# A change to a kernel

A Trainium2 kernel in raw Bass. Each change is traced through the code before it is run; then its result is given, and at the end why.

## The inputs

From the reference program:

~~~python
D_MODEL = 1024
BATCH = 1
SEQ = 256
DEPTH = 4
N_MIXERS = 3
HEAD_DIM = 64
PLE_DIM = 256
D_FF = 4 * D_MODEL
NORM_EPS = 1e-6
NEG_INF = -1e30
Q_BLOCK = 128
REL_BUCKETS = 32
REL_MAX_DIST = 128
REL_HEADS = D_MODEL // HEAD_DIM
DA_HEADS = D_MODEL // (2 * HEAD_DIM)
DA_IN = 3 * D_MODEL
NSA_HEADS = D_MODEL // HEAD_DIM
NSA_KV_GROUPS = 4
NSA_GROUP_SIZE = NSA_HEADS // NSA_KV_GROUPS
NSA_CMP_LEN = 32
NSA_CMP_STRIDE = 16
NSA_CMP_HIDDEN = 256
NSA_SEL_LEN = 64
NSA_TOP_N = 16
NSA_WINDOW = 512
NSA_Q_CHUNK = 64
NSA_FORCE_SCORE = 1e4
NSA_KV_DIM = NSA_KV_GROUPS * HEAD_DIM
NSA_IN = NSA_HEADS * HEAD_DIM + 6 * NSA_KV_DIM + 3 * NSA_HEADS
FOX_HEADS = D_MODEL // HEAD_DIM
FOX_IN = 3 * D_MODEL + FOX_HEADS
N_DA = (DEPTH + 2) // 3
N_NSA = (DEPTH + 1) // 3
N_FOX = DEPTH // 3
DEPTH_2 = 2
D_FF_2 = 2816
SSD_EXPAND = 2
SSD_D_INNER = SSD_EXPAND * D_MODEL
SSD_HEAD_DIM = 64
SSD_HEADS = SSD_D_INNER // SSD_HEAD_DIM
SSD_GROUPS = 4
SSD_HPG = SSD_HEADS // SSD_GROUPS
def setup_inputs(seed=0):
    out = dict(first_inputs(seed))
    for name, value in second_inputs(seed + 1).items():
        if name != "x":
            out[name + "_2"] = value
    return out
def setup_inputs(seed=0):
    import zlib
    import numpy as np
    out = dict(_drawn_inputs(seed))
    spreads = {}
    factors = {'da_subln': 2.905,
     'ln_ffn1_2': 8.0,
     'ln_mix_2': 7.162,
     'conv_b_2': 30.361,
     'd_skip_2': 28.112,
     'ssd_norm_2': 39.371,
     'q_lora_norm_2': 8.0,
     'kv_lora_norm_2': 8.0,
     'q_norm_2': 8.0,
     'k_norm_2': 8.0,
     'ln_ffn2_2': 8.0}
    for name, (base, spread) in spreads.items():
        noise = np.random.default_rng([zlib.crc32(name.encode()), seed]).standard_normal(out[name].shape)
        drawn = base * np.exp(spread * noise) if base else spread * noise
        out[name] = __import__('jax').numpy.asarray(drawn.astype(out[name].dtype))
    for name, factor in factors.items():
        out[name] = (out[name] * factor).astype(out[name].dtype)
    return out
~~~

## The kernel

This version passes the check below. Parts that the changes do not touch are left out, as marked.

~~~python
import math
from contextlib import ExitStack, contextmanager
import numpy as np
import concourse.bass as bass
from concourse import mybir
from concourse.alu_op_type import AluOpType as ALU
F32 = mybir.dt.float32
F32R = mybir.dt.float32r
I32 = mybir.dt.int32
ACT = mybir.ActivationFunctionType
AX = mybir.AxisListType
P = 128
D = 1024
S = 256
NT = S // P
DC = D // P
# ... lines 17 to 19 left out
NS = 4
BLK = 2048
# ... lines 22 to 32 left out
        self.eng, self.n, self.per, self.i, self.last = eng, {}, {}, None, None
        self.m = 0
    def adds(self, s, k=1):
        self.n[s] = self.n.get(s, 0) + k
        self.last = s
        return k
    def skip(self, s, k=1):
        self.n[s] = self.n.get(s, 0) + k
    def sofar(self, s, back=0):
        v = self.n.get(s, 0) - back
        if self.i is not None and self.per.get(s, 0):
            return self.i * self.per[s] + v
        return v
    def next(self, s, k=1):
        self.skip(s, k)
        return self.sofar(s)
# ... lines 49 to 111 left out
def build(nc, d, out, stop=None):
    ctx = ExitStack()
    with ctx:
        sb = lambda n, s, dt=F32: ctx.enter_context(nc.sbuf_tensor(n, s, dt))
        sem = lambda n: ctx.enter_context(nc.semaphore(n))
        raw = sb("raw", [P, NS, BLK])
# ... lines 118 to 122 left out
        ah, al = ahl[:, :, 0, :], ahl[:, :, 1, :]
        ar = sb("ar", [P, 14336])
        ar_r = sb("ar_r", [P, 4096], F32R)
        ident = sb("ident", [P, P])
# ... lines 127 to 133 left out
        ps = ctx.enter_context(nc.psum_tensor("ps", [P, 8, 512], F32))
# ... lines 135 to 139 left out
        s_mm = sem("s_mm")
        s_md = sem("s_md")
# ... lines 142 to 144 left out
        s_gd = sem("s_gd")
# ... lines 146 to 150 left out
        s_d = sem("s_d")
# ... lines 152 to 162 left out
        s_oh = sem("s_oh")
        s_ol = sem("s_ol")
        s_hr = sem("s_hr")
        s_hs = sem("s_hs")
        s_hh = sem("s_hh")
        s_hl = sem("s_hl")
        s_tg = sem("s_tg")
        s_pt0 = sem("s_pt0")
        s_pth = sem("s_pth")
        s_ptl = sem("s_ptl")
        s_sg = sem("s_sg")
        s_x = sem("s_x")
# ... lines 175 to 181 left out
        s_pt = sem("s_pt")
        s_pc = sem("s_pc")
# ... lines 184 to 190 stand in the diff
        s_wo = sem("s_wo")
        s_small = sem("s_small")
# ... lines 193 to 216 left out
        s_yq = sem("s_yq")
        s_dn = sem("s_dn")
        s_yt = sem("s_yt")
        s_yh = sem("s_yh")
        s_yd = sem("s_yd")
        s_yk = sem("s_yk")
        s_ywa = sem("s_ywa")
        s_ywd = sem("s_ywd")
# ... lines 225 to 255 left out
        def view(t, at, shape):
            n = math.prod(shape[1:])
            v = t[:, at:at + n]
            if len(shape) == 2:
                return v
            names = "abcd"[:len(shape) - 1]
            return v.rearrange(f"p ({' '.join(names)}) -> p {' '.join(names)}", **{c: s for c, s in zip(names[1:], shape[2:])})
        qk = view(ar, 0, [P, DC, 2, S])
        vv = view(ar, 4096, [P, NT, D])
        bias = view(ar, 6144, [P, H64, S])
# ... lines 266 to 268 left out
        orow = yT[:, :, :].rearrange("p c t -> p (c t)").rearrange("p (q n) -> p q n", q=NT)
        rr = view(ar, 13312, [P, 2, 2, S])
        hh = view(ar_r, 0, [P, 4, 2, S])
        hl = view(ar_r, 2048, [P, 4, 2, S])
# ... lines 273 to 281 stand in the diff
            return t[:, slot, 0:kc * cols].rearrange("p (k n) -> p k n", n=cols)
# ... lines 283 to 289 stand in the diff
            if n >= NS:
# ... lines 291 to 297 stand in the diff
            src = w.rearrange("(k p) n -> p k n", p=P)
            load(E, [(v[:, 0:half, :], src[:, 0:half, :]), (v[:, half:, :], src[:, half:, :])], cols * kc)
        def sp_wide(E, w, cols, kc=DC):
            for k in range(0, kc, BLK // cols):
                sp_cols(E, w[k * P:(k + BLK // cols) * P, :], cols, BLK // cols)
# ... lines 303 to 311 stand in the diff
            for u in range(3):
                strip(u)
            for u in range(n):
                sp_cols(E, w2[S * u:S * u + S, :], D, 2)
                if u + 3 < n:
                    strip(u + 3)
        def sp_glu(E, w13, w2, between=None):
# ... lines 319 to 329 left out
        def act_hi(E):
# ... lines 331 to 334 left out
            if n >= NS:
                E.eng.wait_ge(*read[n - NS])
            slot = n % NS
            E.eng.wait_ge(s_raw[slot], landed[n])
            nc.scalar.activation(wh[:, slot, 0:sizes[n]], raw[:, slot, 0:sizes[n]], ACT.Copy).then_inc(s_hi, E.adds(s_hi))
        def dve_lo(E):
# ... lines 341 to 346 left out
            nc.vector.tensor_tensor(wl[:, slot, 0:sizes[n]], raw[:, slot, 0:sizes[n]], wh[:, slot, 0:sizes[n]].bitcast(F32), ALU.subtract).then_inc(s_lo, E.adds(s_lo))
        def pe_block(E, cols, kc):
            n = E.m
            E.m += 1
            E.eng.wait_ge(s_lo, n + 1)
            return n, wv(wh, n % NS, cols, kc), wv(wl, n % NS, cols, kc)
        def ends(E, n, last, s):
            last.then_inc(s, E.adds(s))
            read[n] = (s, E.n[s])
        def mm3(o, wa, wb, xa, xb, start, stop):
            nc.tensor.matmul(o, wa, xa, start=start, stop=False)
            nc.tensor.matmul(o, wa, xb, start=False, stop=False)
            return nc.tensor.matmul(o, wb, xa, start=False, stop=stop)
        def pe_T(E, xa, xb, b0, s, cols=S, kc=DC, k0=0, first=True, final=True, width=S, between=None):
# ... lines 361 to 373 left out
        def pe_freeing(E, b0, s):
            n, a, b = pe_block(E, S, DC)
            for k in range(DC):
                for m in range(2):
                    c = slice(m * P, (m + 1) * P)
                    last = mm3(bank(b0)[:, m, :], a[:, k, c], b[:, k, c], ah[:, k], al[:, k], k == 0 and m == 0, k == DC - 1 and m == 1)
# ... lines 380 to 386 stand in the diff
                def both(ks):
                    for k in ks:
                        last = nc.tensor.matmul(o, a[:, k, c], ahl[:, k].rearrange("p a t -> p (a t)"), start=k == 0, stop=k == DC - 1)
                    return last
# ... lines 391 to 398 stand in the diff
        def dve_halves(E, b0, dst):
            E.eng.wait_ge(s_md, E.next(s_md))
            nc.vector.tensor_copy(dst, ps[:, b0:b0 + 2, S:]).then_inc(s_d, E.adds(s_d))
# ... lines 402 to 421 stand in the diff
                n, a, b = pe_block(E, cols, kc)
                final = i == len(kcs) - 1
# ... lines 424 to 431 left out
        def act_copy(E, dsts, b0):
            for n, dst in enumerate(dsts):
                E.eng.wait_ge(s_mm, E.next(s_mm))
                nc.scalar.activation(dst, bank(b0 + n) if len(dst.shape) == 3 else ps[:, b0 + n, :], ACT.Copy).then_inc(s_ev, E.adds(s_ev))
                act_hi(E)
        def pe_sums(E, pair, pairs, b, at=0):
# ... lines 438 to 463 left out
        def act_square(E, pair, src, s=s_sq):
            nc.scalar.activation(sq[:, 2 * pair:2 * pair + 2, :], src, ACT.Square).then_inc(s, E.adds(s))
        def act_std(E, nch, b):
            E.eng.wait_ge(s_ss, E.next(s_ss))
            nc.scalar.activation(std, ps[:, b, S:S + 2], ACT.Sqrt, scale=1.0 / (nch * P), bias=epsc).then_inc(s_std, E.adds(s_std))
        epsc = sm[:, 612:613]
# ... lines 470 to 480 left out
        def act_normed(E, nch, b, oh, mid=0, hi=0):
# ... lines 482 to 489 left out
        def dve_normed(E, src, gcol, nch, b, oh, ol, mid=0, lo=0):
# ... lines 491 to 494 left out
            def low(c):
                E.eng.wait_ge(s_oh, E.next(s_oh))
                nc.vector.tensor_tensor(ol[:, c, :], tn[:, c, :], oh[:, c, :].bitcast(F32), ALU.subtract).then_inc(s_ol, E.adds(s_ol))
# ... lines 498 to 505 left out
        def act_scaled(E, gcol, squares=True, his=(), chunks=range(DC), freed=False):
            for c in chunks:
                if freed:
                    E.eng.wait_ge(s_fr, E.next(s_fr))
                if c in his:
                    for _ in range(his[c]):
                        act_hi(E)
                E.eng.wait_ge(s_x, E.next(s_x))
                if gcol is None:
                    nc.scalar.activation(ah[:, c, :], xT[:, c, :], ACT.Copy).then_inc(s_oh, E.adds(s_oh))
                else:
                    nc.scalar.activation(ah[:, c, :], xT[:, c, :], ACT.Copy, scale=gcol(c)).then_inc(s_oh, E.adds(s_oh))
                if squares and c % 2:
                    act_square(E, c // 2, xT[:, c - 1:c + 1, :], s_qd)
        def dve_scaled(E, gcol, c):
            E.eng.wait_ge(s_oh, E.next(s_oh))
            if gcol is None:
                nc.vector.tensor_tensor(al[:, c, :], xT[:, c, :], ah[:, c, :].bitcast(F32), ALU.subtract).then_inc(s_ol, E.adds(s_ol))
            else:
                nc.vector.scalar_tensor_tensor(out=al[:, c, :], in0=xT[:, c, :], scalar=gcol(c), in1=ah[:, c, :].bitcast(F32),
# ... lines 526 to 562 stand in the diff
                nc.vector.scalar_tensor_tensor(out=xT[:, c, :], in0=ps[:, 6 + c % 4 // 2, (c % 2) * S:(c % 2) * S + S], scalar=post(c), in1=xT[:, c, :],
                                               op0=ALU.mult, op1=ALU.add).then_inc(s_x, E.adds(s_x))
                if c:
                    dve_scaled(E, gcol, c - 1)
            dve_scaled(E, gcol, DC - 1)
            dve_lo(E)
        def pe_row_chunks(E, b):
            for c in (2 * b, 2 * b + 1):
                for q in range(NT):
# ... lines 572 to 584 stand in the diff
            if k in (1, 3):
                pe_row_chunks(E, 2 + k // 2)
        def pe_outs(E, late):
            for u in range(4):
                E.eng.wait_ge(s_ol, E.next(s_ol, 2))
                blk, a, b = pe_block(E, D, 2)
                for q in range(NT):
# ... lines 592 to 594 left out
                    for h in range(2):
                        for k in range(2):
                            w = slice(512 * h, 512 * h + 512)
                            last = mm3(ps[:, 4 + 2 * q + h, :], ah[:, 2 * u + k, t], al[:, 2 * u + k, t], a[:, k, w], b[:, k, w],
                                       u == 0 and k == 0, u == 3 and k == 1)
                        if u == 3 and (q, h) != (1, 1):
                            last.then_inc(s_mm, E.adds(s_mm))
# ... lines 602 to 607 stand in the diff
        def pe_down(E, u, n, s, after=None):
            E.eng.wait_ge(s_hl, E.next(s_hl))
            blk, a, b = pe_block(E, D, 2)
            for m in range(DC):
# ... lines 612 to 615 left out
                if m == DC - 1:
                    ends(E, blk, last, s if u == n - 1 else s_wd)
                elif u == n - 1 and m % 2:
# ... lines 619 to 625 stand in the diff
                t = slice(q * P, (q + 1) * P)
# ... lines 627 to 633 stand in the diff
            ends(E, blk, last, s if u == n - 1 else s_wd)
        def pe_mlp(E):
            back, hs0 = E.n.get(s_hr, 0), E.n.get(s_hs, 0)
            def h(u, between=None):
                if u == 3:
# ... lines 639 to 675 stand in the diff
            dve_rstd(E)
# ... lines 677 to 681 left out
            for u in range(2):
                E.eng.wait_ge(s_md, E.next(s_md))
                relu(u)
            for u in range(N_MLP):
                if u >= 2:
                    dve_halves(E, 2 - 2 * (u % 2), rr[:, u % 2])
                    relu(u)
                    dve_lo(E)
# ... lines 690 to 726 stand in the diff
            pe_freeing(E, 7, s_mm)
        def act_ple(E, gcol):
            act_hi(E)
            def gate(j):
                E.eng.wait_ge(s_mm, E.next(s_mm))
                nc.scalar.activation(sg[:, 2 * j:2 * j + 2, :], bank(4 + j), ACT.Tanh, scale=0.5).then_inc(s_sg, E.adds(s_sg))
# ... lines 733 to 738 left out
            act_scaled(E, gcol, chunks=range(0, 4), freed=True)
            gate(3)
            act_scaled(E, gcol, chunks=range(4, DC - 1), freed=True)
# ... lines 742 to 753 stand in the diff
            add(0)
# ... lines 755 to 780 left out
        def dve_fin(E):
            E.eng.wait_ge(s_xt, 4)
            for q, h, _ in ROWS:
                f = fin[:, q, 512 * h:512 * h + 512]
                E.eng.wait_ge(s_dn, E.next(s_dn))
                nc.vector.scalar_tensor_tensor(out=f, in0=ps[:, 4 + 2 * q + h, :], scalar=0.5, in1=f, op0=ALU.mult, op1=ALU.add).then_inc(s_fin, E.adds(s_fin))
        def sp_fin(E):
            rows = out[0].rearrange("(q p) n -> q p n", p=P)
            for i, (q, h, _) in enumerate(ROWS):
                E.eng.wait_ge(s_fin, i + 1)
                E.eng.dma_start(rows[q, :, 512 * h:512 * h + 512], fin[:, q, 512 * h:512 * h + 512]).then_inc(s_out, 16)
            E.eng.wait_ge(s_out, 16 * 4)
        def pe_glu(E, s_up, final=False):
            base, tgs, hs0 = E.n.get(s_hr, 0), E.n.get(s_tg, 0), E.n.get(s_hs, 0)
            def h(u, between=None):
                if u >= 2:
                    E.eng.wait_ge(s_hs, hs0 + 2 * u - 3)
                pe_wide(E, 2, s_md, between)
                if u >= 2:
                    E.eng.wait_ge(s_hs, hs0 + 2 * u - 2)
# ... lines 801 to 803 left out
                pe_wide(E, 0, s_md)
            def spread():
                pe_spread(E, 7, s_rs)
                if final:
                    pe_x_rows(E, 3)
            pe_pair(E, 0, s_md)
            pe_added_sums(E, 7)
            if final:
                for i in range(3):
                    pe_x_rows(E, i)
# ... lines 814 to 826 left out
            E.eng.wait_ge(s_ywa, E.next(s_ywa, 2))
            for b in range(4):
                if b == 2:
                    E.eng.wait_ge(s_ywd, E.next(s_ywd, 2))
# ... lines 831 to 835 left out
        def act_glu(E, final=False):
# ... lines 837 to 843 left out
            for u in range(N_GLU):
# ... lines 845 to 847 left out
                nc.scalar.activation(tg[:, u % 2], gr[:, u % 2], ACT.Tanh, scale=0.5).then_inc(s_hh, E.adds(s_hh))
# ... lines 849 to 895 left out
        def dve_added(E, scale, gcol=None, los=(0, 0, 0, 1), s=s_x, ready=s_md, b0=4):
# ... lines 897 to 919 left out
        def pe_strip(E, kind, b, m, blk, s=s_mm):
# ... lines 921 to 930 left out
        def act_strip(E, kind, i, b, rooted="k", hi=True):
# ... lines 932 to 961 left out
        def pe_attention_strips(E, score, value, wide, evicted, scd, rooted="k", tail=None):
# ... lines 963 to 1017 left out
        def act_attention(E, n, squares=False, strips=None, rooted="k", deep=16, tail=None, middle=None, first=None):
# ... lines 1019 to 1028 left out
            def square(j):
                E.eng.wait_ge(s_od, E.next(s_od))
                if E.seen(s_hn, 1):
                    E.eng.wait_ge(s_hn, E.sofar(s_hn, 1))
                for q in range(NT):
                    act = nc.scalar.activation(osq[:, j % 2, q, :], o4[:, q, j, :], ACT.Square, accum_out=hs[:, 8 * q + j:8 * q + j + 1])
                act.then_inc(s_hn, E.adds(s_hn))
# ... lines 1036 to 1062 left out
        def dve_attention(E, n, kind, table, wide=64, strips=None, deep=16, tail=None, middle=None):
            pt = E.n.get(s_pt, 0)
            def scaled(j):
                E.eng.wait_ge(s_sc, E.next(s_sc))
                if j >= 2:
                    E.eng.wait_ge(s_pt, pt + j - 1)
                for q, (a, b) in enumerate(COLS):
                    w = b - a
                    scale = 0.125 if kind == "fox" else r8[:, q:q + 1]
                    tab = bias[:, 2 * (j % 8):2 * (j % 8) + 2, S - w:] if table else mask[:, S - w:].unsqueeze(1).to_broadcast([P, 2, w])
                    op = nc.vector.scalar_tensor_tensor(out=scb[:, j % 2, :, a:b], in0=ps[:, 2 * (j % 2):2 * (j % 2) + 2, a:b], scalar=scale, in1=tab,
                                                        op0=ALU.mult, op1=ALU.add)
                op.then_inc(s_scd, E.adds(s_scd))
                E.eng.wait_ge(s_scd, E.sofar(s_scd))
                for q, (a, b) in enumerate(COLS):
                    op = nc.vector.tensor_reduce(nm[:, j % 2, :, q], scb[:, j % 2, :, a:b], AX.X, ALU.max, negate=True)
                op.then_inc(s_mx, E.adds(s_mx))
# ... lines 1080 to 1166 left out
        def act_turn(E, scale=1.0, oh=None, banks=range(4)):
# ... lines 1168 to 1174 left out
        def dve_turn(E, scale=1.0, oh=None, ol=None, banks=range(4)):
# ... lines 1176 to 1194 left out
        packs, at = [], 0
# ... lines 1196 to 1315 left out
        def dve_lam_end(E):
            E.eng.wait_ge(s_mixa, E.next(s_mixa, 2))
            for n, layer in enumerate(DA_L):
                nc.vector.tensor_scalar(lamn[:, n:n + 1], lsum[:, n, 1:2], lsum[:, n, 0:1], -LAM_INIT[layer], ALU.subtract, ALU.add).then_inc(s_d, E.adds(s_d))
                nc.vector.tensor_scalar(subl[:, n:n + 1], g2[:, n:n + 1], 1.0 - LAM_INIT[layer], None, ALU.mult).then_inc(s_d, E.adds(s_d))
        g1 = lambda layer, which: (lambda c: gT[:, (layer * 4 + which) * DC + c:(layer * 4 + which) * DC + c + 1])
        gg = lambda name, layer, n: (lambda c: g2[:, G2[name] + layer * n + c:G2[name] + layer * n + c + 1])
        def sp_qkv(E, w, between=None, narrow=None):
# ... lines 1324 to 1331 left out
        def pe_first(E, b, s=s_mm):
# ... lines 1333 to 1343 left out
            pe_strip(E, "v", b, 1, blk)
        def pe_da(E, layer):
# ... lines 1346 to 1351 stand in the diff
                pe_pair(E, 0, s_mm, s2=s_km)
            pe_value_strip(E, 6)
# ... lines 1354 to 1396 left out
        def act_subln(E, half):
            E.eng.wait_ge(s_hn, E.sofar(s_hn))
            h = h3[:, :, 4 * half:4 * half + 4]
            nc.scalar.activation(h, h, ACT.Sqrt, scale=1.0 / P, bias=epsc).then_inc(s_mixa, E.adds(s_mixa))
            E.skip(s_mix, 2)
        def dve_subln(E, half):
# ... lines 1403 to 1407 left out
            for b in (2 * half, 2 * half + 1):
                o, r = o4[:, :, 2 * b:2 * b + 2, :], h3[:, :, 2 * b:2 * b + 2]
# ... lines 1410 to 1418 stand in the diff
        fm = view(ar, 10496, [P, S])
        fn = view(ar, 10752, [P, S])
        fc = view(ar, 11008, [P, S])
        fsel = view(ar_r, 0, [P, 8, P])
        fcl = view(ar_r, 1024, [P, S])
# ... lines 1424 to 1430 stand in the diff
            E.eng.wait_ge(s_lo, n + 1)
            for k in range(kc):
                c = slice(k * cols, k * cols + P)
# ... lines 1434 to 1454 left out
        def act_forget(E):
# ... lines 1456 to 1459 left out
            nc.scalar.activation(fn[0:H64, :], fn[0:H64, :], ACT.Ln, bias=1.0).then_inc(s_mixa, E.adds(s_mixa))
# ... lines 1461 to 1526 left out
        def sp_nsa(E):
            w = d["nsa_w_in"][0]
            E.eng.wait_ge(s_x, 8)
# ... lines 1530 to 1538 left out
            for i in range(1, 4):
# ... lines 1540 to 1546 stand in the diff
            scd, e, pcs, od = (E.n.get(s, 0) for s in (s_scd, s_e, s_pc, s_od))
# ... lines 1548 to 1700 left out
        def act_nsa(E):
# ... lines 1702 to 1738 left out
            def between(j):
                if j in (0, 2, 4):
                    i = j // 2 + 1
                    E.eng.wait_ge(s_mm, E.next(s_mm))
                    nc.scalar.activation(qk[:, 2 * i:2 * i + 2, 0, :], bank(7), ACT.Copy).then_inc(s_ev, E.adds(s_ev))
                elif j == 1:
                    E.eng.wait_ge(s_gz, 1)
                    nc.scalar.activation(ge, gz, ACT.Exp, scale=-2.0 * math.sqrt(2.0 / math.pi)).then_inc(s_gx, 1)
                elif j == 5:
                    E.eng.wait_ge(s_kd, E.next(s_kd))
                    act_keys(E, 1, 7)
                elif j == 6:
                    E.eng.wait_ge(s_mm, E.next(s_mm))
                    act_values(E, vwin, 7)
                elif j == 9:
                    E.eng.wait_ge(s_cm, 1)
                    nc.scalar.activation(pc[:, :, :, 0:NCMP], pc[:, :, :, 0:NCMP], ACT.Exp).then_inc(s_cx, 1)
                elif j in (10, 13):
                    E.eng.wait_ge(s_ct, {10: 1, 13: 2}[j])
                    nc.scalar.activation(pcT, ps[:, 7, :].rearrange("p (g n) -> p g n", g=4), ACT.Copy).then_inc(s_cc, 1)
                if j < 7:
                    act_hi(E)
# ... lines 1761 to 1765 left out
        def dve_nsa(E):
# ... lines 1767 to 1773 left out
            for gp in range(2):
                src = ps[64 * gp:64 * gp + 64, 1, :].rearrange("p (g n a t) -> p g n a t", g=2, a=8, t=2)
                root = st[64 * gp:64 * gp + 64, :].rearrange("p (n a t) -> p n a t", a=8, t=2)
# ... lines 1777 to 1809 left out
            def between(j):
# ... lines 1811 to 1897 left out
        bh, bl = view(ar_r, 0, [P, DC, S]), view(ar_r, 2048, [P, DC, S])
# ... lines 1899 to 1980 left out
        def pe_ssd(E, layer):
            four, eight, dt = 4 * layer, 8 * layer, 9 * layer
# ... lines 1983 to 2132 left out
        def act_ssd(E, layer):
            four, eight, dt = 4 * layer, 8 * layer, 9 * layer
# ... lines 2135 to 2198 left out
            def square(g, q):
                E.eng.wait_ge(s_gt, eight + 2 * g + q + 1)
                nc.scalar.activation(zt[:, q, :], xs[:, q, g, :], ACT.Square, accum_out=ssum[:, q, g:g + 1]).then_inc(s_s2, 1)
# ... lines 2202 to 2271 left out
        def dve_ssd(E, layer):
            four, eight, dt = 4 * layer, 8 * layer, 9 * layer
# ... lines 2274 to 2431 left out
        def score_rope(j, c, q, a, b):
            lo = slice(64 * c, 64 * c + 64)
            return nc.tensor.matmul(ps[:, 2 * (j % 2) + c, a:b], qkr[lo, j, 0, q * P:(q + 1) * P], qkr[lo, j, 1, 0:b - a], start=False, stop=q == NT - 1)
# ... lines 2435 to 2440 stand in the diff
                for q in range(NT):
                    t = slice(q * P, (q + 1) * P)
# ... lines 2443 to 2460 left out
            E.eng.wait_ge(s_ol, E.next(s_ol, 4))
# ... lines 2462 to 2548 left out
            def last_bank(k):
                if k == 2:
                    E.eng.wait_ge(s_od, od + 4)
                    pe_turn_bank(E, 3, orow)
            gate(3, banks)
# ... lines 2554 to 2560 stand in the diff
            E.skip(s_gd, 4)
            pe_pair(E, 4, s_md, xa=bh, xb=bl)
            pe_T(E, bh, bl, 6, s_md)
            pe_T(E, bh, bl, 7, s_md)
        def act_mla(E, layer, gcol):
            kc, qc, eight = 5 * layer, 6 * layer, 8 * layer
# ... lines 2567 to 2580 left out
            nc.scalar.activation(kn[:, :, :], kn[:, :, :], ACT.Sqrt, scale=1.0 / 192, bias=epsc).then_inc(s_kc, 1)
            for b in range(4):
# ... lines 2583 to 2586 left out
                nc.scalar.activation(ge1[:, b % 2], bank(b) if b else gsum0[:, :, :], ACT.Tanh, scale=0.5).then_inc(s_sg, E.adds(s_sg))
# ... lines 2588 to 2592 left out
            for b in range(4):
                E.eng.wait_ge(s_tp, E.next(s_tp))
                nc.scalar.activation(qkn[:, 2 * b:2 * b + 2, 1, :], bank(4 + b), ACT.Copy, scale=gqk).then_inc(s_ev, E.adds(s_ev))
            E.eng.wait_ge(s_gd, eight + 4)
            for q in range(NT):
                E.eng.wait_ge(s_mm, E.next(s_mm))
                nc.scalar.activation(qrsq[:, q], ps[:, 2 + q, :].rearrange("p (h n) -> p h n", n=64), ACT.Square).then_inc(s_qc, 1)
# ... lines 2600 to 2720 left out
        def dve_mla(E, layer, gcol):
# ... lines 2722 to 2751 left out
            def scaled(j):
                E.eng.wait_ge(s_sc, E.next(s_sc))
                for c in range(2):
                    for q, (a, b) in enumerate(COLS):
                        k = 8 * q + 2 * j + c
                        op = nc.vector.scalar_tensor_tensor(out=scb[:, j % 2, c, a:b], in0=ps[:, 2 * (j % 2) + c, a:b], scalar=rq[:, k:k + 1], in1=mask[:, S - (b - a):],
                                                            op0=ALU.mult, op1=ALU.add)
                op.then_inc(s_scd, E.adds(s_scd))
                E.eng.wait_ge(s_scd, E.sofar(s_scd))
                for q, (a, b) in enumerate(COLS):
                    op = nc.vector.tensor_reduce(nm[:, j % 2, :, q], scb[:, j % 2, :, a:b], AX.X, ALU.max, negate=True)
                op.then_inc(s_mx, E.adds(s_mx))
# ... lines 2764 to 2794 left out
            def low(c):
                E.eng.wait_ge(s_oh, E.next(s_oh))
                nc.vector.tensor_tensor(bl[:, c, :], mg[:, c, :], bh[:, c, :].bitcast(F32), ALU.subtract).then_inc(s_ol, E.adds(s_ol))
            for b in range(4):
                g, m = ge2[b][:, :, :], mg[:, 2 * b:2 * b + 2, :]
                E.eng.wait_ge(s_md, E.next(s_md))
# ... lines 2801 to 2816 left out
        def act_mix(E):
            for b in range(4):
                E.eng.wait_ge(s_x, E.next(s_x, 2))
                act_square(E, b, xT[:, 2 * b:2 * b + 2, :])
            act_normed(E, DC, 0, ah, hi=1)
        def pe_second(E, layer):
            pe_glu(E, s_dn)
            pe_mix(E)
            pe_ssd(E, layer)
            pe_mla(E, layer)
            pe_glu(E, s_dn, layer + 1 == DEPTH2)
# ... lines 2828 to 2851 left out
        def _(eng):
            E = Track(eng)
            sp_first(E)
# ... lines 2855 to 2861 stand in the diff
                    sp_fox(E)
# ... lines 2863 to 2867 left out
        def _(eng):
# ... lines 2869 to 2876 left out
        def _(eng):
# ... lines 2878 to 2894 left out
        def _(eng):
# ... lines 2896 to 2899 left out
            for layer in range(DEPTH):
# ... lines 2901 to 2904 left out
                elif layer == 1:
# ... lines 2906 to 2912 stand in the diff
            for layer in range(DEPTH2):
                act_second(E, layer)
            if E.m != len(sizes):
                raise ValueError(f"{E.m} blocks rounded, {len(sizes)} loaded")
        @block.vector
        def _(eng):
# ... lines 2919 to 2921 left out
            for layer in range(DEPTH):
# ... lines 2923 to 2938 left out
                elif layer == 1:
# ... lines 2940 to 2946 stand in the diff
            for layer in range(DEPTH2):
                dve_second(E, layer)
            if E.m != len(sizes):
# ... lines 2950 to 2969 left out
~~~

## The check

Each version is built for the chip and then run in the instruction-level simulator with its race detector on. The run must end, and the outputs must be finite and agree with the reference within bounds. A version can fail by a data race, a semaphore race, a deadlock, NaN or inf, wrong values, a read of memory that it has not written, or a refusal by the build. The simulator fills memory that was never written with NaN and refuses most reads of bytes that still belong to an earlier tile.

## Change 1, to the kernel above

~~~diff
--- before.py
+++ after.py
@@ -184,7 +184,8 @@
         s_o = sem("s_o")
         s_od = sem("s_od")
         s_g = sem("s_g")
-        s_p = sem("s_p")
+        s_emb = sem("s_emb")
+        s_emv = sem("s_emv")
         s_out = sem("s_out")
         s_cin = sem("s_cin")
         s_xs = sem("s_xs")
@@ -273,9 +274,8 @@
         sq = view(ar, 0, [P, DC, S])
         tn = view(ar, 2048, [P, DC, S])
         sg = view(ar, 2048, [P, DC, S])
-        pT = view(ar_r, 0, [P, 2, S])
-        pTl = view(ar_r, 2048, [P, 2, S])
-        prow = view(ar, 4096, [P, NT, S])
+        pT, pTl = hh[:, 3], hl[:, 3]
+        emb = view(ar, 10240, [P, 4, S])
         std, r2 = view(sm, 608, [P, 2]), view(sm, 610, [P, 2])
         bank = lambda b: ps[:, b, :].rearrange("p (g t) -> p g t", g=2)
         def wv(t, slot, cols, kc):
@@ -283,7 +283,7 @@
         sizes = []
         landed = []
         read = {}
-        def load(E, parts, size):
+        def load(E, parts, size, least=P * 8):
             n = E.m
             E.m += 1
             slot = n % NS
@@ -291,7 +291,7 @@
                 E.eng.wait_ge(s_lo, n - NS + 1)
             for dst, src in parts:
                 E.eng.dma_start(dst, src).then_inc(s_raw[slot], E.adds(s_raw[slot], 16))
-            sizes.append(max(size, P * 8))
+            sizes.append(max(size, least))
             landed.append(E.n[s_raw[slot]])
         def sp_cols(E, w, cols, kc):
             v, half = wv(raw, E.m % NS, cols, kc), kc // 2
@@ -303,9 +303,14 @@
         def sp_strips(E, w):
             for a in range(0, w.shape[1], S):
                 sp_cols(E, w[:, a:a + S], S, w.shape[0] // P)
-        def sp_downs(E, w):
-            for a in range(0, w.shape[0], S):
-                sp_cols(E, w[a:a + S, :], D, 2)
+        def sp_outs(E, w, layer):
+            for u in range(4):
+                sp_cols(E, w[S * u:S * u + S, :], D, 2)
+                if u == 1:
+                    tokens = d["p"][layer, 0].rearrange("(q p) n -> p q n", p=P)
+                    v = wv(raw, E.m % NS, S, NT)
+                    load(E, [(v[:, q:q + 1, :], tokens[:, q:q + 1, :]) for q in range(NT)], NT * S, 0)
+            sp_cols(E, d["ple_w"][layer][:, 0:512], 512, 2)
         def sp_mlp(E, w1, w2):
             n = w1.shape[1] // S
             strip = lambda u: sp_cols(E, w1[:, S * u:S * u + S], S, DC)
@@ -380,7 +385,7 @@
                 if k < DC - 1:
                     last.then_inc(s_fr, E.adds(s_fr))
             ends(E, n, last, s)
-        def pe_wide(E, b0, s, between=None):
+        def pe_wide(E, b0, s, between=None, at=DC - 1):
             n, a, b = pe_block(E, S, DC)
             for m in range(2):
                 c, o = slice(m * P, (m + 1) * P), ps[:, b0 + m, :]
@@ -391,8 +396,8 @@
                 both(range(4))
                 for k in range(DC):
                     nc.tensor.matmul(o[:, 0:S], b[:, k, c], ah[:, k], start=False, stop=False)
-                if between is not None and m == 0:
-                    between()
+                    if between is not None and m == 0 and k == at:
+                        between()
                 last = both(range(4, DC))
                 if m:
                     ends(E, n, last, s)
@@ -402,20 +407,32 @@
             E.eng.wait_ge(s_d, E.sofar(s_d))
             nc.vector.tensor_tensor(dst, ps[:, b0:b0 + 2, 0:S], dst, ALU.add).then_inc(s_hs, E.adds(s_hs))
             E.eng.wait_ge(s_hs, E.sofar(s_hs))
-        def pe_pair(E, b0, s, after=None, xa=ah, xb=al, first=True, final=True, s2=None):
+        def pe_pair(E, b0, s, after=None, xa=ah, xb=al, first=True, final=True, s2=None, high=True):
             n0, a0, l0 = pe_block(E, S, DC)
             n1, a1, l1 = pe_block(E, S, DC)
+            four = [(j, m, n, a, b) for j, n, a, b in ((0, n0, a0, l0), (1, n1, a1, l1)) for m in range(2)]
             for k in range(DC):
-                E.eng.wait_ge(s_ol, E.next(s_ol))
-                for j, n, a, b in ((0, n0, a0, l0), (1, n1, a1, l1)):
-                    for m in range(2):
+                if k or not high:
+                    E.eng.wait_ge(s_ol, E.next(s_ol))
+                    for j, m, n, a, b in four:
                         c = slice(m * P, (m + 1) * P)
                         last = mm3(bank(b0 + j)[:, m, :], a[:, k, c], b[:, k, c], xa[:, k], xb[:, k],
                                    first and k == 0 and m == 0, final and k == DC - 1 and m == 1)
-                    if k == DC - 1:
-                        ends(E, n, last, s2 if j and s2 is not None else s)
+                        if k == DC - 1 and m:
+                            ends(E, n, last, s2 if j and s2 is not None else s)
+                else:
+                    E.eng.wait_ge(s_oh, E.sofar(s_oh) + 1)
+                    for j, m, n, a, b in four:
+                        c = slice(m * P, (m + 1) * P)
+                        nc.tensor.matmul(bank(b0 + j)[:, m, :], a[:, 0, c], xa[:, 0], start=first and m == 0, stop=False)
+                        nc.tensor.matmul(bank(b0 + j)[:, m, :], b[:, 0, c], xa[:, 0], start=False, stop=False)
+                    E.eng.wait_ge(s_ol, E.next(s_ol))
+                    for j, m, n, a, b in four:
+                        nc.tensor.matmul(bank(b0 + j)[:, m, :], a[:, 0, m * P:(m + 1) * P], xb[:, 0], start=False, stop=False)
                 if after is not None:
                     after(k)
+            if high:
+                E.skip(s_oh, DC)
         def pe_rows(E, xa, xb, out, s, cols=512, kcs=(4, 4)):
             k0 = 0
             for i, kc in enumerate(kcs):
@@ -526,37 +543,46 @@
                                                op0=ALU.mult, op1=ALU.subtract).then_inc(s_ol, E.adds(s_ol))
         ssq = view(sm, 616, [P, NT, 2])
         def act_rows_post(E, gcol, squares, ahead):
-            for _ in range(ahead):
+            for n in range(ahead):
                 act_hi(E)
+                if n == 1:
+                    E.eng.wait_ge(s_pt0, E.next(s_pt0))
+                    nc.scalar.activation(pT, bank(0), ACT.Copy).then_inc(s_pth, E.adds(s_pth))
             def square(q, h):
                 E.eng.wait_ge(s_mm, E.next(s_mm))
                 nc.scalar.activation(sq[:, 4 * q + 2 * h:4 * q + 2 * h + 2, :], bank(4 + 2 * q + h), ACT.Square, accum_out=ssq[:, q, h:h + 1]).then_inc(s_yq, E.adds(s_yq))
+            def part(q):
+                E.eng.wait_ge(s_yq, E.sofar(s_yq))
+                nc.scalar.activation(ssq[:, q, 0:1], ssq[:, q, 0:1], ACT.Identity, scale=1.0 / D, bias=epsc).then_inc(s_yh, E.adds(s_yh))
             def root(q):
-                E.eng.wait_ge(s_yh, E.next(s_yh))
-                nc.scalar.activation(std[:, q:q + 1], std[:, q:q + 1], ACT.Sqrt, scale=1.0 / D, bias=epsc).then_inc(s_yd, E.adds(s_yd))
-            def scaled(q):
-                E.eng.wait_ge(s_yk, E.next(s_yk))
-                nc.scalar.activation(orow[:, q, 0:512], ps[:, 4 + 2 * q, :], ACT.Copy, scale=r2[:, q:q + 1]).then_inc(s_ywa, E.adds(s_ywa))
-            square(0, 0)
-            square(0, 1)
-            root(0)
-            square(1, 0)
-            scaled(0)
-            square(1, 1)
-            root(1)
-            scaled(1)
-            act_scaled(E, gcol, squares)
+                E.eng.wait_ge(s_yh, E.sofar(s_yh))
+                E.eng.wait_ge(s_yq, E.sofar(s_yq))
+                nc.scalar.activation(std[:, q:q + 1], ssq[:, q, 1:2], ACT.Sqrt, scale=1.0 / D, bias=ssq[:, q, 0:1]).then_inc(s_yd, E.adds(s_yd))
+            for q in range(NT):
+                square(q, 0)
+                part(q)
+                square(q, 1)
+                root(q)
+            E.eng.wait_ge(s_yk, E.next(s_yk, NT))
+            nc.scalar.activation(orow[:, 1, 0:512], ps[:, 6, :], ACT.Copy, scale=r2[:, 1:2]).then_inc(s_ywa, E.adds(s_ywa))
+            act_scaled(E, gcol, squares, {4: 1} if ahead else {})
+            if ahead:
+                E.eng.wait_ge(s_emb, E.next(s_emb))
+                nc.scalar.activation(emb[:, 0:2, :], bank(2), ACT.Copy)
+                nc.scalar.activation(emb[:, 2:4, :], bank(3), ACT.Copy).then_inc(s_emv, E.adds(s_emv))
             act_hi(E)
         def dve_rows_post(E, post, gcol, ahead):
-            for _ in range(ahead):
+            for n in range(ahead):
                 dve_lo(E)
+                if n == 1:
+                    E.eng.wait_ge(s_pt0, E.next(s_pt0))
+                    nc.vector.tensor_copy(pTl, bank(1)).then_inc(s_ptl, E.adds(s_ptl))
             for q in range(NT):
-                E.eng.wait_ge(s_yq, E.next(s_yq, 2))
-                nc.vector.tensor_tensor(std[:, q:q + 1], ssq[:, q, 0:1], ssq[:, q, 1:2], ALU.add).then_inc(s_yh, E.adds(s_yh))
                 E.eng.wait_ge(s_yd, E.next(s_yd))
                 nc.vector.reciprocal(r2[:, q:q + 1], std[:, q:q + 1]).then_inc(s_yk, E.adds(s_yk))
                 E.eng.wait_ge(s_yk, E.sofar(s_yk))
-                nc.vector.tensor_scalar(orow[:, q, 512:D], ps[:, 5 + 2 * q, :], r2[:, q:q + 1], None, ALU.mult).then_inc(s_ywd, E.adds(s_ywd))
+                for h in range(q, 2):
+                    nc.vector.tensor_scalar(orow[:, q, 512 * h:512 * h + 512], ps[:, 4 + 2 * q + h, :], r2[:, q:q + 1], None, ALU.mult).then_inc(s_ywd, E.adds(s_ywd))
             for c in range(DC):
                 if c % 2 == 0:
                     E.eng.wait_ge(s_yt, E.next(s_yt))
@@ -572,13 +598,9 @@
                     o = ps[:, 6 + b % 2, (c % 2) * S + q * P:(c % 2) * S + (q + 1) * P]
                     last = nc.tensor.transpose(o, orow[:, q, c * P:(c + 1) * P], ident[:, :])
             last.then_inc(s_yt, E.adds(s_yt))
-        def pe_held(n, b):
-            for _ in range(n):
-                nc.tensor.matmul(ps[:, b, 0:S], ah[:, 0, 0:P], ah[:, 0], start=True, stop=True)
-        def pe_rows_turned(E, held=0):
-            pe_held(held, 0)
-            E.eng.wait_ge(s_ywa, E.next(s_ywa, 2))
-            E.eng.wait_ge(s_ywd, E.next(s_ywd, 2))
+        def pe_rows_turned(E):
+            E.eng.wait_ge(s_ywa, E.next(s_ywa))
+            E.eng.wait_ge(s_ywd, E.next(s_ywd, 3))
             for b in range(2):
                 pe_row_chunks(E, b)
         def pe_rows_later(E, k):
@@ -602,6 +624,8 @@
                 ends(E, blk, last, s_mm if u == 3 else s_wd)
                 if u == 0 and late is not None:
                     late()
+                if u == 1:
+                    pe_p_rows(E)
         yps = ps[:, 4:8, :].rearrange("p b (g t) -> p (b g) t", g=2)
         N_MLP = F_MLP // S
         N_GLU = F_GLU // S
@@ -619,7 +643,7 @@
                     last.then_inc(s, E.adds(s))
                 if u == n - 1 and after is not None:
                     after(m)
-        def pe_down_rows(E, u, n, s):
+        def pe_down_rows(E, u, n, s, ring=4):
             E.eng.wait_ge(s_hl, E.next(s_hl))
             blk, a, b = pe_block(E, D, 2)
             for q in range(NT):
@@ -627,7 +651,7 @@
                 for h in range(2):
                     for k in range(2):
                         w = slice(512 * h, 512 * h + 512)
-                        last = mm3(ps[:, 4 + 2 * q + h, :], hh[:, u % 4, k, t], hl[:, u % 4, k, t], a[:, k, w], b[:, k, w],
+                        last = mm3(ps[:, 4 + 2 * q + h, :], hh[:, u % ring, k, t], hl[:, u % ring, k, t], a[:, k, w], b[:, k, w],
                                    u == 0 and k == 0, u == n - 1 and k == 1)
                     if u == n - 1 and (q, h) != (1, 1):
                         last.then_inc(s, E.adds(s))
@@ -639,37 +663,36 @@
                     E.eng.wait_ge(s_hr, back + 2)
                 if u >= 4:
                     E.eng.wait_ge(s_hs, hs0 + u - 3)
-                pe_wide(E, 2 - 2 * (u % 2), s_md, between)
+                pe_wide(E, 2 - 2 * (u % 2), s_md, between, 3)
             def spread():
                 pe_spread(E, 7, s_rs)
-            pe_rows_turned(E, 18)
+            E.eng.wait_ge(s_pth, E.next(s_pth))
+            E.eng.wait_ge(s_ptl, E.next(s_ptl))
+            pe_embed(E, s_emb)
             pe_pair(E, 0, s_md, lambda k: pe_rows_later(E, k))
             pe_added_sums(E, 7)
+            E.eng.wait_ge(s_emv, E.next(s_emv))
             h(2, spread)
             E.eng.wait_ge(s_st, E.next(s_st))
             for u in range(N_MLP):
-                if u == N_MLP - 1:
-                    E.eng.wait_ge(s_hs, hs0 + N_MLP - 2)
-                    pe_p_rows(E)
-                pe_down_rows(E, u, N_MLP, s_mm)
+                pe_down_rows(E, u, N_MLP, s_mm, 3)
                 if u + 3 < N_MLP:
                     h(u + 3)
             E.skip(s_hr, N_MLP)
             E.skip(s_hs, N_MLP - 2)
         def act_mlp(E):
+            act_std(E, DC, 7)
             act_hi(E)
-            act_std(E, DC, 7)
             act_hi(E)
             E.skip(s_rs)
             for u in range(N_MLP):
                 E.eng.wait_ge(s_hr, E.next(s_hr))
-                nc.scalar.activation(hh[:, u % 4], rr[:, u % 2], ACT.Square).then_inc(s_hh, E.adds(s_hh))
+                nc.scalar.activation(hh[:, u % 3], rr[:, u % 2], ACT.Square).then_inc(s_hh, E.adds(s_hh))
                 if u >= 2:
                     act_hi(E)
                 if u >= 2 and u < N_MLP - 1:
                     act_hi(E)
                 if u == N_MLP - 1:
-                    act_p_rows(E)
                     act_hi(E)
                     act_hi(E)
         def dve_mlp(E):
@@ -690,37 +713,32 @@
                 E.eng.wait_ge(s_hh, E.next(s_hh))
                 nc.vector.tensor_tensor(rr[:, u % 2], rr[:, u % 2], rr[:, u % 2], ALU.mult).then_inc(s_d, E.adds(s_d))
                 E.eng.wait_ge(s_d, E.sofar(s_d))
-                nc.vector.tensor_tensor(hl[:, u % 4], rr[:, u % 2], hh[:, u % 4].bitcast(F32), ALU.subtract).then_inc(s_hl, E.adds(s_hl))
-                if u == 0 or 2 <= u < N_MLP - 1:
+                nc.vector.tensor_tensor(hl[:, u % 3], rr[:, u % 2], hh[:, u % 3].bitcast(F32), ALU.subtract).then_inc(s_hl, E.adds(s_hl))
+                if u < N_MLP - 1:
                     dve_lo(E)
-                if u == N_MLP - 1:
-                    dve_p_rows(E)
+                else:
                     dve_lo(E)
                     dve_lo(E)
         def pe_p_rows(E):
-            E.eng.wait_ge(s_p, E.next(s_p, 16))
-            for c in range(2):
-                for q in range(NT):
-                    last = nc.tensor.transpose(bank(0)[:, c, q * P:(q + 1) * P], prow[:, q, c * P:(c + 1) * P], ident[:, :])
-            last.then_inc(s_pt0, E.adds(s_pt0))
-        def act_p_rows(E):
-            E.eng.wait_ge(s_pt0, E.next(s_pt0))
-            nc.scalar.activation(pT[:, :, :], bank(0), ACT.Copy).then_inc(s_pth, E.adds(s_pth))
-        def dve_p_rows(E):
-            E.eng.wait_ge(s_pth, E.next(s_pth))
-            nc.vector.tensor_tensor(pTl[:, :, :], bank(0), pT[:, :, :].bitcast(F32), ALU.subtract).then_inc(s_ptl, E.adds(s_ptl))
-        def pe_ple(E):
-            E.eng.wait_ge(s_ptl, E.next(s_ptl))
-            n, a, b = pe_block(E, D, 2)
-            for m in range(DC):
+            n, a, b = pe_block(E, S, NT)
+            for at, t in enumerate((a, b)):
+                for c in range(2):
+                    for q in range(NT):
+                        last = nc.tensor.transpose(bank(at)[:, c, q * P:(q + 1) * P], t[:, q, c * P:(c + 1) * P].bitcast(F32), ident[:, :])
+            ends(E, n, last, s_pt0)
+        def pe_embed(E, s, mid=None):
+            n, a, b = pe_block(E, 512, 2)
+            for m in range(4):
+                if m == 3:
+                    pe_rows_turned(E)
                 c = slice(m * P, (m + 1) * P)
                 for k in range(2):
-                    last = mm3(bank(m // 2)[:, m % 2, :], a[:, k, c], b[:, k, c], pT[:, k], pTl[:, k], k == 0, k == 1)
-                if m == DC - 1:
-                    ends(E, n, last, s_md)
-                elif m % 2:
-                    last.then_inc(s_md, E.adds(s_md))
-            pe_rows_turned(E)
+                    last = mm3(bank(2 + m // 2)[:, m % 2, :], a[:, k, c], b[:, k, c], pT[:, k], pTl[:, k], k == 0, k == 1)
+                if m == 1 and mid is not None:
+                    last.then_inc(mid, E.adds(mid))
+            ends(E, n, last, s)
+        def pe_ple(E):
+            pe_embed(E, s_md, s_md)
             pe_pair(E, 4, s_mm, lambda k: pe_rows_later(E, k))
             E.skip(s_sg, 4)
             pe_T(E, ah, al, 6, s_mm)
@@ -742,12 +760,16 @@
             act_scaled(E, gcol, chunks=range(DC - 1, DC))
             act_hi(E)
         def dve_ple(E, gcol):
+            E.skip(s_emv)
             dve_lo(E)
             def add(j):
                 w = sg[:, 2 * j:2 * j + 2, :]
-                E.eng.wait_ge(s_md, E.next(s_md))
+                if j < 2:
+                    E.eng.wait_ge(s_emv, E.sofar(s_emv))
+                else:
+                    E.eng.wait_ge(s_md, E.next(s_md))
                 E.eng.wait_ge(s_sg, E.next(s_sg))
-                nc.vector.scalar_tensor_tensor(out=w, in0=w, scalar=1.0, in1=bank(j), op0=ALU.add, op1=ALU.mult).then_inc(s_d, E.adds(s_d))
+                nc.vector.scalar_tensor_tensor(out=w, in0=w, scalar=1.0, in1=emb[:, 2 * j:2 * j + 2, :] if j < 2 else bank(j), op0=ALU.add, op1=ALU.mult).then_inc(s_d, E.adds(s_d))
                 E.eng.wait_ge(s_d, E.sofar(s_d))
                 x = xT[:, 2 * j:2 * j + 2, :]
                 nc.vector.scalar_tensor_tensor(out=x, in0=w, scalar=0.5, in1=x, op0=ALU.mult, op1=ALU.add).then_inc(s_x, E.adds(s_x, 2))
@@ -1346,6 +1368,7 @@
             evicted, scd = evictions(E, "k"), E.n.get(s_scd, 0)
             score = pe_scores_heads(lambda j: qk[:, j, 1, :])
             if layer == 0:
+                E.skip(s_oh, DC)
                 pe_chunks(E, 0, s_mm)
                 pe_T(E, ah, al, 1, s_km)
             else:
@@ -1410,9 +1433,7 @@
                 nc.vector.tensor_tensor(o, o, r.unsqueeze(3).to_broadcast([P, NT, 2, P]), ALU.mult).then_inc(s_mix, E.adds(s_mix))
         def sp_rest(E, layer):
             sp_mlp(E, d["mlp_w1"][layer], d["mlp_w2"][layer])
-            E.eng.wait_ge(s_x, 24 * layer + 8)
-            E.eng.dma_start(prow[:, :, :], d["p"][layer, 0].rearrange("(q p) n -> p q n", p=P)).then_inc(s_p, 16)
-            sp_cols(E, d["ple_w"][layer], D, 2)
+            sp_cols(E, d["ple_w"][layer][:, 512:D], 512, 2)
             sp_strips(E, d["ple_gate_w"][layer])
         onesw = ones[:, 0:1].to_broadcast([P, S])
         fx = view(ar, 10240, [P, S])
@@ -1424,7 +1445,7 @@
         fpk = view(ar, 11264, [P, 8])
         def sp_fox(E):
             sp_qkv(E, d["fox_w_in"][0], narrow=d["fox_w_in"][0][:, 3072:3088])
-            sp_downs(E, d["fox_w_out"][0])
+            sp_outs(E, d["fox_w_out"][0], 2)
         def pe_narrow(E, cols, kc, xa, xb, b, s):
             n = E.m
             E.m += 1
@@ -1540,7 +1561,7 @@
                 strip(S * i)
             strip(2048)
             strip(2304)
-            sp_downs(E, d["nsa_w_out"][0])
+            sp_outs(E, d["nsa_w_out"][0], 1)
         def pe_nsa(E):
             for name in NSA_EV:
                 nsa_ev[name] = E.next(s_ev)
@@ -2435,6 +2456,7 @@
         def pe_mla(E, layer):
             kc, qc, eight = 5 * layer, 6 * layer, 8 * layer
             ev, sg = E.sofar(s_ev), E.sofar(s_sg)
+            E.skip(s_oh, 6)
             E.eng.wait_ge(s_ol, E.next(s_ol, 2))
             for b in range(2):
                 n, wa, wb = pe_block(E, 1024, 2)
@@ -2554,7 +2576,7 @@
             values(3)
             for s in (s_scd, s_e, s_pc, s_od, s_sg):
                 E.skip(s, 4)
-            pe_pair(E, 4, s_md, last_bank)
+            pe_pair(E, 4, s_md, last_bank, high=False)
             pe_T(E, ah, al, 6, s_md)
             E.eng.wait_ge(s_sg, E.sofar(s_sg))
             pe_T(E, ah, al, 7, s_md)
@@ -2855,7 +2877,7 @@
             for layer in range(DEPTH):
                 if layer % 3 == 0:
                     sp_qkv(E, d["da_w_in"][layer // 3], sp_consts if layer == 0 else None)
-                    sp_downs(E, d["da_w_out"][layer // 3])
+                    sp_outs(E, d["da_w_out"][layer // 3], layer)
                 elif layer == 1:
                     sp_nsa(E)
                 else:
@@ -2906,7 +2928,7 @@
                     act_nsa(E)
                 else:
                     act_fox(E)
-                act_rows_post(E, g1(layer, 2), True, 3)
+                act_rows_post(E, g1(layer, 2), True, 4)
                 act_mlp(E)
                 act_rows_post(E, None, False, 0)
                 act_ple(E, g1(layer + 1, 0) if layer + 1 < DEPTH else gg("ln_ffn1_2", 0, 8))
@@ -2940,7 +2962,7 @@
                     dve_nsa(E)
                 else:
                     dve_fox(E)
-                dve_rows_post(E, g1(layer, 1), g1(layer, 2), 3)
+                dve_rows_post(E, g1(layer, 1), g1(layer, 2), 4)
                 dve_mlp(E)
                 dve_rows_post(E, g1(layer, 3), None, 0)
                 dve_ple(E, g1(layer + 1, 0) if layer + 1 < DEPTH else gg("ln_ffn1_2", 0, 8))
~~~

### Trace

1. The hunks, in order.
 - `s_p` becomes `s_emb` and `s_emv`.
 - `pT, pTl = hh[:, 3], hl[:, 3]`; `prow` is gone; `emb` sits at ar 10240.
 - `load` takes `least`.
 - `sp_outs` adds a block of p rows after u=1 and a 512-column half of ple_w at the end.
 - `pe_wide` gains `at`; `pe_pair` gains `high`, which waits on `s_oh`.
 - The row norms are redone on ACT (`part`, `root`) and DVE (three scalings), with `ahead` 4.
 - `pe_held` is gone. `pe_rows_turned` waits for 1 and 3.
 - The MLP uses a ring of 3 in hh/hl, and `act_std` moves first.
 - `pe_p_rows` transposes both halves into banks 0 and 1; `pe_embed` writes banks 2 and 3.
 - `dve_ple` reads `emb` for j<2. There are skips of `s_oh` in pe_da and pe_mla.

2. Block counts. SP now loads o0,o1,P,o2,o3,e0,s0,s1,s2,d0,..., then e1 and the gates: two blocks more per layer. ACT gains one from `ahead` 4 and one from `{4: 1}`. DVE gains one from `ahead`; in dve_mlp, `u == 0 or 2 <= u < N_MLP - 1` gave 14 and `u < N_MLP - 1` gives 15, so one more. Both are +2, so the totals agree.

3. Can the order block? PE's pair needs the lo halves of s0 and s1 (indices 6, 7) before DVE passes c=4, since `s_yt` 3 comes from `pe_rows_later` inside the pair. So DVE must have done 8 blocks by the end of `ahead`, that is 4 inside attention, whose lines are left out. The old tail bounds ACT: by the end of the MLP it needed 4+32+1+2 = 39 blocks, and it had X+3+1+31, so X is at least 4. DVE's X is not fixed by print; four on both engines fits everything printed.

4. With X=4: ACT n=0 is o3 (index 4, waits for the read of o0). n=1 is e0 (index 5, waits for o1), then the wait on `s_pt0`. PE raises that after u0, u1 and P, all of which are rounded already. n=2 is s0 (waits for P's read, `s_pt0`) and n=3 is s1 (waits for o2). At c=4 comes s2, which waits for o3. The trailing one is d0, which waits for e0's read on `s_emb`, raised before the pair. Nothing circles.

5. MLP trips under the same count. ACT does `act_std`, s3 (waits for s0's read) and d1; at u=2, s4 and d2 after hh(2); at u=15, indices 38, 39 and 40 (e1, g0, g1). The last waits for d14, which PE issues before it needs hl(15). `act_std` waits on sums that PE issues after the pair. PE then waits on `s_emv` before h(2); ACT raises it right after `act_scaled`, with only `s_emb` ahead of it. The order closes.

6. Does a ring of 3 overwrite hh too early? h(u) for u>=3 is issued after `pe_down_rows(u-3)`. ACT writes slot u%3 after relu(u), which follows h(u)'s `s_md`. The skill's tensor engine page has matmuls complete in program order, so down(u-3) has finished reading. u=3 takes slot 0 after down(0); u=15 takes slot 0 after down(12). hl follows hh. Both ACT/DVE and `pe_down_rows(..., 3)` use the same index.

7. pT in hh[:, 3] is ar_r 1536..2047 and pTl is 3584..4095. The MLP no longer touches slot 3, so both survive to `pe_ple`. The writers are ACT from bank 0 and DVE from bank 1; `s_pth` and `s_ptl` are waited on by PE before `pe_embed`. Attention's PE reads of ar_r precede `s_pt0` on the same queue. fsel and fcl end at 1280.

8. P block: size 512 with `least` 0; wh and wl are both written over 0:512, and `pe_block(E, S, NT)` reads exactly that. hi and lo are already rounded, so transposing each as F32 and copying into F32R keeps the values. Operands and output are 4 bytes wide, so the PSUM write rules hold.

9. Banks 0 and 1 at u=1: the turned banks are read under `s_ol`, waited to 4 by then. Which bank each turn uses is in left-out lines; `pe_turn_bank(E, 3, orow)` points to bank index equal to turn index. Meanwhile ACT reads bank 0, DVE bank 1, and PE writes 4 to 7. The pair then rewrites 0 and 1 after the waits on `s_pth` and `s_ptl`.

10. `pe_embed` in the MLP fills banks 2 and 3 after all eight `s_ol`. ACT copies both into emb and increments on the second copy; ACT is a strict FIFO, so the second covers the first. h(2) writes 2 and 3 after `s_emv`. In `pe_ple` the banks carry ple columns 512 to 1023, chunks 4 to 7, matching `bank(j)` for j=2,3. `s_md` gets two increments and DVE takes two.

11. emb is ar 10240..11263. bias ends at 6144+16*256 = 10240; the fox views fx to fc lie here, but are consumed before the output projection, and rr starts at 13312. The next fox writes come after add(0) and add(1).

12. Norm: `part` turns the first sum into sum/D+eps in place after `s_yq`; `root` gives sqrt(second/D + that), which is the mean plus eps. DVE scales (0,0),(0,1),(1,1) and ACT (1,0): `s_ywd` 3 and `s_ywa` 1, as PE waits. While DVE reads 4 and 5, ACT squares 6 and 7; in the second row ACT is on 6 and DVE on 7. PE transposes into 6 and 7 only after both waits. No bank is shared.

13. `pe_pair` with `high`: at k=0 the start falls on m=0 of each bank, first in that bank; m=1 finds cleared bits. a·xa, b·xa and later a·xb are the same three products. The `s_oh` count depends on every ACT round of eight being matched by a pair: rows_post with MLP, rows_post with PLE, DA, glu and mix match in print, layer 0 and mla by skips. NSA, fox and SSD inputs are left out. A missing skip would weaken the wait into a race; no printed line shows one.

14. `pe_wide`: the default `at=DC - 1` keeps the old place; `at` 3 only moves `spread` to bank 7, outside the accumulating bank. The removed SP wait on `s_x` guarded prow alone, and raw is guarded by `s_lo`.

15. Weighing: no printed line gives a fault. The riskiest new access is PE's read of `xa[:, 0]` on `s_oh`, closed by `E.eng.wait_ge(s_oh, E.sofar(s_oh) + 1)` with `E.skip(s_oh, DC)`, provided the hidden pairs match. A deadlock from a different count in attention comes second. The forecast is that it passes.

Verdict before the run: it passes the check (chance of passing: 80 in 100).

### Result

The version failed with a data race.

~~~text
PsumBankConflict: PSUM bank conflict (core 0): PE WRITE(ps) and the earlier DVE READ(ps) both use PSUM bank 5, partitions 0-31, and nothing orders them: the earlier instruction is DVE instruction #1722 and engine PE is only synchronized with DVE instructions through #1721.
Prior Instruction I-27949 : DVE TensorScalarPtr wait:S[s_sg]>=22 out=[dt.float32@ar_set+2560:[[14336, 128], [1, 512]]] in=[dt.float32@ar_set+2560:[[14336, 128], [1, 512]], 1, dt.float32@ps_set+2560:[[4096, 128], [1, 512]]] op0=AluOpType.add reverse0=False op1=AluOpType.mult reverse1=False apply_transpose=False is_tensor_scalar_addr=False is_scalar_tensor_tensor=True is_tensor_tensor_scan=False negate_second_output=False  update:S[s_gd]++1
Current Instruction I-14636 :  PE Matmult out=[dt.float32@ps_set+2560:[[4096, 128], [1, 256]]] in=[dt.float32r@ar_r_set:[[4096, 128], [1, 256]], dt.float32r@wh_set:[[8192, 128], [1, 128]]] start_tensor_calc=True stop_tensor_calc=False tile_size=(128, 128) tile_position=(0, 0) 
~~~

## Trying a fix

PE starts bank 5 with nothing ordering it after DVE #1722's read of it; PE is ordered only through #1721. The write's moving operand is `ar_r` at 0, that is `bh[:, 0]`, so it is `pe_pair(E, 4, s_md, xa=bh, xb=bl)` in `pe_mla`. The read is the MLA gate product of bank 5, second of four. `high=True` opens banks 4 and 5 after the first `s_oh`: ACT's chunk 0 likely needs only the first product. The old `s_ol` wait stood behind DVE's `low(0)`, likely queued after the bank 5 product. A repair can restore that wait here alone; other printed pairs write banks already released. With `high=False` the pair no longer skips `s_oh`, though `low` shows eight increments, so the skip must stand explicitly.

~~~diff
--- before.py
+++ after.py
@@ -2582,5 +2582,6 @@
             pe_T(E, ah, al, 7, s_md)
             E.skip(s_gd, 4)
-            pe_pair(E, 4, s_md, xa=bh, xb=bl)
+            pe_pair(E, 4, s_md, xa=bh, xb=bl, high=False)
+            E.skip(s_oh, DC)
             pe_T(E, bh, bl, 6, s_md)
             pe_T(E, bh, bl, 7, s_md)
~~~

This pair again issues its first matmul after `s_ol`, exactly as in the version that passed, so the bank 5 read is ordered. The explicit skip leaves PE's `s_oh` count unchanged for the following `pe_glu`. The first MLA pair already has `high=False`. The remaining risk is a second fault behind this one, in the later GLU or in left-out callers of `pe_pair`; most of those kinds likely ran before this point, which weighs for a pass. Chance of passing: 86 in 100.

The patched version failed with a data race.

~~~text
PsumBankConflict: PSUM bank conflict (core 0): PE WRITE(ps) and the earlier DVE READ(ps) both use PSUM bank 1, partitions 0-31, and nothing orders them: the earlier instruction is DVE instruction #1886 and engine PE is only synchronized with DVE instructions through #1885. Two engines may not access one 2048-byte PSUM bank within the same 32-partition quadrant at the same time, reads included and whether or not their bytes overlap (here partitions 0-127 on DVE and 0-127 on PE): the bank is one single-ported RAM per partition and the hardware does not arbitrate. On trn2 the NEFF runs to completion and NRT reports TRAINIUM_NC_ERROR_TYPE_PSUM_COLLISION (NRT_EXEC_COMPLETED_WITH_ERR, code 1004), a colliding read can return corrupted data and a colliding Activation or DVE write is mostly dropped; measured for every pairing of a PE write, an Activation read or write and a DVE read or write in one block, clean across quadrants and across banks. Order the two with a semaphore wait, or put them on different banks. (neuron-cc's scheduler fences such pairs, in a pass concourse does not run; Tile
~~~

### A second try, on top of the first

The first fault is gone: the bank 5 report is no more, and another of the same kind, further on, now shows. DVE #1886 reads bank 1 and PE, ordered only through #1885, writes it. The message is cut before its instructions, so the place is inferred. It lies 164 DVE instructions past the MLA product, likely where one GLU ends and the next begins. There `pe_pair(E, 0, s_md)` in `pe_glu` opens banks 0 and 1 on the first `s_oh`. That proves only what ACT's chunk 0 needed, likely one step of `dve_added`, not DVE's next read. The old `s_ol` wait stood behind DVE's low half of chunk 0, hence behind that read. A repair can restore it at this pair, with `s_oh` still counted.

~~~diff
--- before.py
+++ after.py
@@ -829,5 +829,6 @@
                 if final:
                     pe_x_rows(E, 3)
-            pe_pair(E, 0, s_md)
+            pe_pair(E, 0, s_md, high=False)
+            E.skip(s_oh, DC)
             pe_added_sums(E, 7)
             if final:
~~~

The GLU pair again waits on `s_ol` before its first write, as in the version that passed, and the skip keeps the `s_oh` total. The early start on the high half stays in the MLP, PLE and remaining pairs. The main risk is that the cut message belongs to a left-out caller of `pe_pair`; a later hidden fault is less likely, since layer 1 of the second part repeats layer 0's code. Chance of passing: 77 in 100.

The patched version passed the check.

The run confirms that restoring the `s_ol` wait at both pairs clears the check; the patched version was not run on a chip. It adds more order than is shown to be needed: all four `pe_glu` calls give up the early start, and which one failed is not shown, since the second message is cut before its instructions and the lines around the call are left out. The first try's "other printed pairs write banks already released" was false, as the second run shows. Its "eight increments" rest on calls left out, and the `low` order was guessed.

## Why change 1 failed

The rule is in the message and the skill's PSUM page: two engines on one bank and quadrant must be ordered. A wait on the high half orders PE after what that half needed, and after no later DVE read.

Before the change, every first write of a pair stood behind `s_ol`, raised by DVE itself. As DVE's queue is in order, that wait covered the reads queued ahead of the low half. The passing runs bear this out at both pairs, though left-out lines hold the exact order.

A chip is exposed too: a collision raises an error and can spoil data, and an early write can destroy an operand not yet read.

The trace in hindsight. Step 13 went wrong. It treated the new wait as a matter of counts ("depends on every ACT round of eight being matched by a pair") and of the products. It did not ask what else the first wait on `s_ol`, which change 1 moves behind the first writes, had held back: the first write to banks b0 and b0+1. Its "DA, glu and mix match in print" also claims more than the print shows, since the body of `pe_mix` is left out and `act_glu` is printed only in part.

Step 9 checked bank reuse for the MLP pair on banks 0 and 1, and step 10 for `pe_embed` and `h(2)` on banks 2 and 3. No step checked the banks of the call with `xa=bh, xb=bl`, or of the pair in `pe_glu`. For the first, the printed code shows four `s_md` raises for banks 4 to 7, then a pair on bank 4 again, with `E.skip(s_gd, 4)` and no wait between. For the second, the `dve_added` lines that would settle it are left out.

Step 15 singled out the read of `xa[:, 0]`, which the new wait does cover; the unordered access was the write by the same matmul. Its forecast of a pass was therefore wrong. The miscount feared in step 13 was not what the runs reported: the patched version keeps the `s_oh` totals of both pairs as change 1 had them.

To carry over. When a matmul's wait is moved to an earlier semaphore, check at every call site which other engines' reads and writes of its output bank the old wait also ordered before the first write, and whether something still orders them, not only when the new operand is ready.
